# A change to a kernel

A Trainium2 kernel in Tile. Each change is traced through the code before it is run; then its result is given, and at the end why.

## The inputs

From the reference program:

~~~python
D_MODEL = 1024
BATCH = 1
SEQ = 1024
DEPTH = 2
HEAD_DIM = 64
ATTN_HEADS = 8
ATTN_KV_HEADS = 2
ATTN_GROUP = ATTN_HEADS // ATTN_KV_HEADS
WINDOW = 128
ATTN_BLOCK = 128
ROPE_THETA = 10000.0
RET_HEADS = 4
RET_DK = 64
RET_DV = 64
RET_CHUNK = 128
GLA_HEADS = 4
GLA_DK = 32
GLA_DV = 64
GLA_CHUNK = 64
GLA_GATE_RANK = 16
GLA_GATE_NORMALIZER = 16.0
EPS = 1e-6
ATTN_W = ATTN_HEADS * HEAD_DIM
RET_W = RET_HEADS * RET_DV
GLA_W = GLA_HEADS * GLA_DV
D_MIX = ATTN_W + RET_W + GLA_W
IN_SIZES = (
    ATTN_HEADS * HEAD_DIM, ATTN_KV_HEADS * HEAD_DIM, ATTN_KV_HEADS * HEAD_DIM, ATTN_W,
    RET_HEADS * RET_DK, RET_HEADS * RET_DK, RET_HEADS * RET_DV, RET_W,
    GLA_HEADS * GLA_DK, GLA_HEADS * GLA_DK, GLA_HEADS * GLA_DV, GLA_W,
    GLA_GATE_RANK,
)
D_IN = sum(IN_SIZES)
IN_SPLITS = [int(s) for s in np.cumsum(IN_SIZES)[:-1]]
kernel_name = "hymba_style_swa_retention_gla_hybrid"
_drawn_inputs = setup_inputs
def setup_inputs(seed: int = 0) -> dict:
    key = jax.random.key(seed)
    ks = jax.random.split(key, 16)
    f32 = jnp.float32
    x = jax.random.normal(ks[0], (BATCH, SEQ, D_MODEL), f32)
    c = jax.random.normal(ks[1], (BATCH, D_MODEL), f32)
    positions = jnp.broadcast_to(jnp.arange(SEQ, dtype=jnp.int32)[None, :], (BATCH, SEQ))
    w_mod = jax.random.normal(ks[2], (DEPTH, D_MODEL, 3 * D_MODEL), f32) * (0.5 * D_MODEL ** -0.5)
    b_mod = jax.random.normal(ks[3], (DEPTH, 3 * D_MODEL), f32) * 0.01
    pre_norm_gain = 1.0 + 0.02 * jax.random.normal(ks[4], (DEPTH, D_MODEL), f32)
    post_norm_gain = 1.0 + 0.02 * jax.random.normal(ks[5], (DEPTH, D_MODEL), f32)
    w_in = jax.random.normal(ks[6], (DEPTH, D_MODEL, D_IN), f32) * (D_MODEL ** -0.5)
    attn_sinks = 0.5 * jax.random.normal(ks[7], (DEPTH, ATTN_HEADS), f32)
    gla_gate_w = jax.random.normal(ks[8], (DEPTH, GLA_GATE_RANK, GLA_HEADS * GLA_DK), f32) * (GLA_GATE_RANK ** -0.5)
    gla_gate_b = 0.01 * jax.random.normal(ks[9], (DEPTH, GLA_HEADS * GLA_DK), f32)
    gla_norm_gain = 1.0 + 0.02 * jax.random.normal(ks[10], (DEPTH, GLA_DV), f32)
    w_out = jax.random.normal(ks[11], (DEPTH, D_MIX, D_MODEL), f32) * (D_MIX ** -0.5)
    return {"x": x, "c": c, "positions": positions, "w_mod": w_mod, "b_mod": b_mod,
            "pre_norm_gain": pre_norm_gain, "post_norm_gain": post_norm_gain, "w_in": w_in,
            "attn_sinks": attn_sinks, "gla_gate_w": gla_gate_w, "gla_gate_b": gla_gate_b,
            "gla_norm_gain": gla_norm_gain, "w_out": w_out}
def setup_inputs(seed=0):
    import zlib
    import numpy as np
    out = dict(_drawn_inputs(seed))
    spreads = {}
    factors = {'b_mod': 2.88,
     'pre_norm_gain': 3.588,
     'post_norm_gain': 6.445,
     'attn_sinks': 22.73,
     'gla_gate_b': 8.0,
     'gla_norm_gain': 8.0}
    for name, (base, spread) in spreads.items():
        noise = np.random.default_rng([zlib.crc32(name.encode()), seed]).standard_normal(out[name].shape)
        drawn = base * np.exp(spread * noise) if base else spread * noise
        out[name] = __import__('jax').numpy.asarray(drawn.astype(out[name].dtype))
    for name, factor in factors.items():
        out[name] = (out[name] * factor).astype(out[name].dtype)
    return out
~~~

## The kernel

This version passes the check below. Parts that the changes do not touch are left out, as marked.

~~~python
import math
from contextlib import ExitStack
import numpy as np
import concourse.bass as bass
import concourse.tile as tile
from concourse import bass_utils, mybir
from concourse._compat import with_exitstack
F32 = mybir.dt.float32
F32R = mybir.dt.float32r
I32 = mybir.dt.int32
BF16 = mybir.dt.bfloat16
AF = mybir.ActivationFunctionType
ALU = mybir.AluOpType
AX = mybir.AxisListType
P = 128
D = 1024
S = 1024
DEPTH = 2
NT = S // P
NP_ = NT // 2
KT = D // P
# ... lines 22 to 25 left out
D_IN = 3088
UNITS = [
    ("gg", GG), ("rg", RG),
    ("rq", RQ), ("rk", RK), ("rv", RV),
    ("gqk", GQ), ("gv", GV),
    ("kv", AK), ("aq0", AQ), ("aq1", AQ + 256),
# ... lines 32 to 41 stand in the diff
    c["ident"] = np.eye(P, dtype=f)
    i = np.arange(P)
    rope = np.power(f(10000.0), -np.arange(0, 64, 2, dtype=f) / f(64))
    ret = f(1.0) / np.power(f(10000.0), np.arange(32, dtype=f) / f(31))
    freq = np.concatenate([rope, ret]).astype(f)
    c["freq"] = np.broadcast_to(freq, (P, 64)).copy()
# ... lines 48 to 65 left out
CNAMES = list(CONSTS)
@with_exitstack
def trunk(ctx: ExitStack, tc: tile.TileContext, ins, cst, out):
    nc = tc.nc
    V, A, G, T = nc.vector, nc.scalar, nc.gpsimd, nc.tensor
    x_in, c_in, pos_in, w_mod, b_mod, pre_g, post_g, w_in, sinks, gw_in, gb_in, gn_in, w_out = [
# ... lines 72 to 78 stand in the diff
    uid = [0]
    def nm(s):
        uid[0] += 1
        return f"{s}_{uid[0]}"
    def t2(dt=F32):
        return gp.tile([P, 512], dt, tag="t2", name=nm("t2"), bufs=B2)
    def t1(dt=F32):
        return gp.tile([P, 256], dt, tag="t1", name=nm("t1"), bufs=B1)
    def stage():
        return gp.tile([P, 512], F32, tag="st", name=nm("st"), bufs=BST)
    def small(w, dt=F32):
        return gp.tile([P, w], dt, tag="sm", name=nm("sm"), bufs=BS)
    def mm():
        return ps.tile([P, 512], F32, tag="mm", name=nm("mm"), bufs=MMB)
    def aux(dt=F32):
# ... lines 94 to 99 stand in the diff
        if EN[k] == "A":
            A.activation(dst, src, AF.Copy)
        else:
            V.tensor_copy(dst, src)
    def dma(k, dst, src):
        {"S": nc.sync, "A": A, "P": G}[EN[k]].dma_start(dst, src)
# ... lines 106 to 110 left out
    def mult(dst, lhsT, rhs, start, stop, cost=None):
        T.matmul(dst, lhsT, rhs, start=start, stop=stop)
        if cost is not None:
            clk[0] += cost
            return
        n = 1
        for d in rhs.shape[1:]:
            n *= d
        c = n / 2400.0
        if rhs.dtype == F32R:
            c = max(c, 0.107 if lhsT.shape[-1] > 64 else 0.055)
        else:
            c = max(4 * c, 0.21 if n > 2 else 0.03)
        clk[0] += c
# ... lines 125 to 127 left out
    def job(gen):
        jobs.append([clk[0], None, gen])
    def flag(name, lat=0.0):
        flags[name] = clk[0] + lat
# ... lines 132 to 146 left out
    def pump():
        moved = True
        while moved:
            moved = False
            for j in list(jobs):
                r = ready(j)
                if r is not None and r <= clk[0]:
                    step(j)
                    moved = True
                    break
    def await_flag(name):
        while name not in flags or flags[name] > clk[0]:
            pump()
            if name in flags and flags[name] <= clk[0]:
                break
            rs = [r for r in map(ready, jobs) if r is not None]
            if name in flags:
                rs.append(flags[name])
            assert rs, name
            clk[0] = max(clk[0], min(rs))
# ... lines 167 to 173 left out
    ident = cload("ident", eng=A)
    ones = cload("ones", eng=A)
    pos_i = gp.tile([8, P], I32, tag="row", name="posi", bufs=2)
    A.dma_start(pos_i, pos_in.rearrange("o (t p) -> (o t) p", p=P))
    freq = cload("freq", eng=A)
    c_act = cp.tile([P, 8], F32, name="c_act")
    th0 = small(8)
    A.activation(th0, c_nat, AF.Tanh, scale=0.5)
    V.scalar_tensor_tensor(c_act, th0, 1.0, c_nat, ALU.add, ALU.mult)
    V.tensor_scalar(c_act, c_act, 0.5, None, ALU.mult)
    mhalf = cp.tile([P, 4], F32, name="mhalf")
    V.memset(mhalf, -0.5)
    xs = dr.tile([NT, P, D], F32, name="xs")
    mixS = dr.tile([NT, P, 2, KT, P], F32, name="mixS")
    aoS = dr.tile([NT, P, 4, P], F32, name="aoS")
    sgS = dr.tile([NT, P, 256], F32, name="sgS")
    srS = dr.tile([NT, P, 256], F32, name="srS")
    tabS = dr.tile([NP_, P, 2, 256], F32, name="tabS")
    junk = cp.tile([P, 512], BF16, name="junk")
    modc = {}
    modg = {}
    def mod_rows(l, j, eng=nc.sync):
        rows = gp.tile([16, P], F32, tag="row", name=nm("rows"), bufs=2)
        eng.dma_start(rows[0:8, :], b_mod[l:l + 1, j * D:(j + 1) * D].rearrange("o (k p) -> (o k) p", p=P))
        eng.dma_start(rows[8:16, :], pre_g[l:l + 1, :].rearrange("o (k p) -> (o k) p", p=P))
        return rows
    def mod_rows_t(rows, pool=aux):
        pr = pool()
        transp(pr[:, 0:16], rows, ident[0:16, 0:16])
# ... lines 203 to 205 left out
    def mod_cols(l, j, hh, pm, rc):
        res = modc[(l, j)]
        ks = slice(4 * hh, 4 * hh + 4)
        if j == 0:
            V.tensor_tensor(res[:, ks], pm[:, 0:4], rc[:, ks], ALU.add)
# ... lines 211 to 216 left out
    def mod_first(rws, between):
        wv = w_mod[0].rearrange("(p k) n -> p k n", k=KT)
# ... lines 219 to 222 left out
        def finish(hh, row, acc):
            pc = mm()
# ... lines 225 to 228 left out
            ks = slice(4 * hh, 4 * hh + 4)
            col = small(4)
            V.tensor_tensor(col, pc[:, 4:8], rc[1][:, ks], ALU.add)
            V.scalar_tensor_tensor(gain[:, ks], col, 1.0, rc[1][:, 8 + 4 * hh:12 + 4 * hh], ALU.add, ALU.mult)
            V.tensor_tensor(shift[:, ks], pc[:, 0:4], rc[0][:, ks], ALU.add)
# ... lines 234 to 247 stand in the diff
                    V.tensor_scalar(acc, wm[1][:, k], c_act[:, k:k + 1], None, ALU.mult)
                else:
                    mark[2] = V.scalar_tensor_tensor(acc, wm[1][:, k], c_act[:, k:k + 1], acc, ALU.mult, ALU.add)
                mult(pm[0:1, :], c_act[:, k:k + 1], wm[0][:, k], k == 0, k == KT - 1)
                if hh == 0 and k == 3:
                    rc.extend(mod_rows_t(r_) for r_ in rws)
                if late is not None and k == FIN:
                    pump()
                    finish(0, *late)
                    pump()
                between(hh, k)
            A.activation(row, pm[0:1, :], AF.Copy)
            if hh == 0:
                late = (row, acc)
        finish(1, row, acc)
        pump()
    def mod_third(l, j):
        wv = w_mod[l].rearrange("(p k) n -> p k n", k=KT)
        if j < 2:
            mod_tile(l, j)
            rows = mod_rows(l, j)
# ... lines 269 to 273 left out
        for hh in range(2):
            c0 = j * D + 512 * hh
# ... lines 276 to 279 left out
            for k in range(KT):
                wt = stage()
# ... lines 282 to 288 left out
            pm = aux()
# ... lines 290 to 302 left out
    def mod_all(l, js, after=None):
# ... lines 304 to 309 left out
    def cw_consts(scale):
        rest = TWO_PI
        cs = []
        for _ in range(4):
# ... lines 314 to 320 left out
    posr = gp.tile([8, P], F32, tag="t1", name="posr", bufs=B1)
# ... lines 322 to 326 left out
    def tables():
# ... lines 328 to 351 left out
        rv = red.rearrange("p (t k) -> p t k", t=NT)
        sn, cs = sincos[:, :, 0, :], sincos[:, :, 1, :]
        A.activation(cs, rv, AF.Sin, scale=0.5)
        A.activation(sn, rv, AF.Sin)
        V.scalar_tensor_tensor(cs, cs, -2.0, cs, ALU.mult, ALU.mult)
        yield
        V.tensor_scalar(cs, cs, 1.0, None, ALU.add)
    def tables_T():
        for p in range(NP_):
            yield L["tt1"]
            rep_ = t2()
            V.tensor_copy(rep_.rearrange("p (s t h k) -> p s t h k", s=2, t=2, h=4),
                          sincos[:, 2 * p:2 * p + 2, :, 0:32].rearrange("p t s k -> p s t k").unsqueeze(3)
                          .to_broadcast((P, 2, 2, 4, 32)))
            yield L["tt2"]
            pt = aux()
            for i in range(4):
                transp(pt[:, i * P:(i + 1) * P], rep_[:, i * P:(i + 1) * P], ident)
# ... lines 370 to 399 stand in the diff
            sg = st[:, 0:128].rearrange("p (k n) -> p k n", k=KT)
# ... lines 401 to 413 stand in the diff
        for a, b in PASSES:
# ... lines 415 to 421 stand in the diff
            await_flag(("hT", l, t))
# ... lines 423 to 428 stand in the diff
        G.tensor_tensor(r, r, mhalf[:, :w], ALU.pow)
        return r
    def rstd2(ss):
        sst = small(1)
        V.tensor_tensor(sst, ss[:, 0:1], ss[:, 1:2], ALU.add)
        return rstd_of(sst, 1, 1.0 / D, EPS)
    hT = {}
    mark = [None] * 4
    def squares(xt):
        ss = small(2)
        for j in range(2):
            A.activation(junk, xt[j], AF.Square, accum_out=ss[:, j:j + 1])
        return ss
# ... lines 442 to 448 stand in the diff
        for j in range(2):
            if EN[f"xn{j}"] == "A":
                A.activation(xn[j], xt[j], AF.Copy, scale=r)
            else:
                V.tensor_scalar(xn[j], xt[j], r, None, ALU.mult)
        yield 0.5 if early else L["pf1"] if soon else L["pre1"]
        pts = {}
        def turn(j):
            pts[j] = aux()
            for k in range(4):
                transp(pts[j][:, k * P:(k + 1) * P], xn[j][:, k * P:(k + 1) * P], ident)
# ... lines 460 to 463 left out
        for j in range(2):
# ... lines 465 to 471 left out
            hf = t2()
# ... lines 473 to 481 left out
            hi = h[:, 0, 4 * j:4 * j + 4, tt * P:(tt + 1) * P]
            lo = h[:, 1, 4 * j:4 * j + 4, tt * P:(tt + 1) * P]
# ... lines 484 to 491 left out
    def load_x(t, xt, eng_):
        for j in range(2):
            eng_.dma_start(xt[j], x_in[0, t * P:(t + 1) * P, 512 * j:512 * j + 512])
    def pre_first(t):
        xt = [t2(), t2()]
        load_x(t, xt, nc.sync)
        yield L["pf3"] + L["pf2"] * (t - 4)
        yield from pre(0, t, xt)
    def mix_tile(dt=F32R):
        return gp.tile([P, 2, KT, P], dt, tag="mx", name=nm("mx"), bufs=2)
    rws = [mod_rows(0, 0, A), mod_rows(0, 1, A)]
    xe = {}
    for t in range(2):
        xk = gp.tile([P, D], F32, tag=f"kT{t}", name=nm("xk"), bufs=1)
        xe[t] = [xk[:, 512 * j:512 * j + 512] for j in range(2)]
        load_x(t, xe[t], A)
    xm = mix_tile(F32).rearrange("p a k q -> p (a k q)")
    for t in (2, 3):
# ... lines 510 to 516 stand in the diff
            pump()
        elif hh == 0 and k == 5:
            clk[0] += 0.6
            pump()
        elif hh == 1 and k == -1:
            for t in (2, 3):
                load_x(t, xe[t], nc.sync)
    mod_first(rws, between)
    with tc.issue_after(mark[0].ins), tc.issue_after(mark[3].ins):
        for t in (2, 3):
# ... lines 527 to 533 stand in the diff
    causal = cload("causal")
    mask2 = cload("mask2", I32)
    curmask = cload("curmask", I32)
    rmask = cload("rmask")
    hmask = cload("hmask")
# ... lines 539 to 541 left out
    kv = {}
    gat = []
    def new_ga():
        gat.append(gp.tile([P, NT * P], F32, tag="kT1", name=nm("gaT"), bufs=1)[0:32, 0:512])
        G.memset(gat[-1], 1.0)
    stR = cp.tile([P, 2, P], F32, name="stR")
    stG = cp.tile([P, 4, 64], F32, name="stG")
# ... lines 549 to 575 left out
    def rotary(dst, src, nh, t, kind):
        s4 = src.rearrange("p (h c k) -> p h c k", h=nh, c=2)
        sn = sincos[:, t, 0, kind * 32:kind * 32 + 32]
        cs = sincos[:, t, 1, kind * 32:kind * 32 + 32]
        a = t1()
        b = t1()
        a4 = a[:, 0:nh * 64].rearrange("p (h c k) -> p h c k", h=nh, c=2)
        b4 = b[:, 0:nh * 64].rearrange("p (h c k) -> p h c k", h=nh, c=2)
        V.tensor_tensor(a4, s4, cs.unsqueeze(1).unsqueeze(1).to_broadcast((P, nh, 2, 32)), ALU.mult)
        snb = sn.unsqueeze(1).to_broadcast((P, nh, 32))
        V.tensor_tensor(b4[:, :, 0, :], s4[:, :, 1, :], snb, ALU.mult)
        V.tensor_tensor(b4[:, :, 1, :], s4[:, :, 0, :], snb, ALU.mult)
        d4 = dst.rearrange("p (h c k) -> p h c k", h=nh, c=2)
        eng("rot0").tensor_tensor(d4[:, :, 0, :], a4[:, :, 0, :], b4[:, :, 0, :], ALU.subtract)
        eng("rot1").tensor_tensor(d4[:, :, 1, :], a4[:, :, 1, :], b4[:, :, 1, :], ALU.add)
    def new_kv():
        kv.clear()
        kv["kT"] = [gp.tile([P, NT * P], F32R, tag=f"kT{a}", name=nm("kT"), bufs=1) for a in range(2)]
        kv["v"] = {}
# ... lines 595 to 603 stand in the diff
        rotary(kr, pk[:, 0:128], 2, t, 0)
        v = kv["v"]
        v[t] = gp.tile([P, P], F32, tag="va", name=nm("va"), bufs=VDB)
        A.activation(v[t], pk[:, 128:256], AF.Copy)
        yield L["kv1"]
        pt = aux()
# ... lines 610 to 645 stand in the diff
        if t == 0:
            G.memset(sm[:, :, 0:128], -1e30)
        else:
            vd = gp.tile([P, P], F32, tag="vd", name=nm("vd"), bufs=3)
            G.tensor_tensor(vd, kv["v"][t], kv["v"][t - 1], ALU.subtract)
        pss = [aux(), aux()]
# ... lines 652 to 663 stand in the diff
            if t > 0:
                copy("sprev", sv, pv[:, :, 0, :])
            V.copy_predicated(sv, curmask.unsqueeze(1).to_broadcast((P, 2, P)), pv[:, :, n // P - 1, :])
        mx = small(4)
        V.tensor_reduce(mx, sm, AX.X, ALU.max, negate=True)
        sums = small(4)
        for h in range(4):
            A.activation(sm[:, h, :], sm[:, h, :], AF.Exp, bias=mx[:, h:h + 1],
                         accum_out=sums[:, h:h + 1])
        rs = small(4)
        V.reciprocal(rs, sums)
        eng("pn").tensor_tensor(sm[:, :, 0:128], sm[:, :, 0:128], rs.unsqueeze(2).to_broadcast((P, 4, P)), ALU.mult)
        yield L["aq3"]
# ... lines 677 to 692 left out
        ao = t1()
# ... lines 694 to 705 left out
    def head_norm_gate(l, t, po, gate, scale, eps, kt0):
        sq = t1()
        A.activation(sq, po, AF.Square)
        ss = small(4)
# ... lines 710 to 720 left out
    def silu2(pg):
        th = t1()
        A.activation(th, pg, AF.Tanh, scale=0.5)
        sg = t1()
        V.scalar_tensor_tensor(sg, th, 1.0, pg, ALU.add, ALU.mult)
        return sg
    def gla_logits(l, t, pg, pa):
        sg = silu2(pg)
        so = t1()
        eng("gso").tensor_tensor(h4(so), h4(sg), gn5[:, l].unsqueeze(1).to_broadcast((P, 4, 64)), ALU.mult)
        dma("ssg", sgS[t], so)
        ga = small(16)
        A.activation(ga, pa, AF.Copy)
        yield L["gz1"]
        if t >= 4:
            yield (0.0, ("z", l, 0))
        pt = aux()
        transp(pt[0:16, 0:P], ga, ident)
        A.activation(gat[l][0:16, (t % 4) * P:(t % 4 + 1) * P], pt[0:16, 0:P], AF.Copy)
        flag(("ga", l, t), L["gz2"])
    las = {}
    def gla_log(l, i):
        for t in range(4 * i, 4 * i + 4):
            yield (0.0, ("ga", l, t))
        z = aux()
        mult(z, gwt[:, l, :], gat[l], True, True)
        flag(("z", l, i))
        e, la = t2(), t2()
        A.activation(e, z, AF.Abs)
        V.tensor_scalar(la, z, 0.0, None, ALU.min)
        A.activation(e, e, AF.Exp, scale=-1.0)
        A.activation(e, e, AF.Ln, bias=1.0)
        V.tensor_tensor(la, la, e, ALU.subtract)
        V.tensor_scalar(la, la, 1.0 / 16.0, None, ALU.mult)
        las[(l, i)] = la
        flag(("la", l, i), L["gl1"])
# ... lines 757 to 779 left out
        for s, dst in enumerate((dC[:, 0:64], dC[:, 64:192], dC[:, 192:384], dB[:, 256:512])):
# ... lines 781 to 797 left out
    QSC = 32.0 ** -0.5
    def gla_core(l, p, qk, vs):
# ... lines 800 to 807 left out
        q1, k1 = a1[:, 0:256], a1[:, 256:512]
        for s, src in enumerate((dC[:, 0:64], dC[:, 64:192], dC[:, 192:384])):
# ... lines 810 to 825 left out
        for c in range(2):
# ... lines 827 to 832 left out
            for s in range(4):
                for h in range(4):
                    r = slice(32 * h, 32 * h + 32)
                    dst = sp[h][:, 0:P].rearrange("p (b i) -> p b i", i=32)[:, :, 8 * s:8 * s + 8]
# ... lines 837 to 866 left out
    def gla_out(l, t, po):
        gate = t1()
# ... lines 869 to 875 left out
    def ret_core(l, t, q, k, v):
# ... lines 877 to 906 left out
        if t < NT - 1:
# ... lines 908 to 910 left out
            for c in range(2):
                r = slice(64 * c, 64 * c + 64)
                blk = stR[r, :, 64 * c:64 * c + 64]
                V.tensor_tensor(blk, blk, pst[r, 0:256].rearrange("p (j n) -> p j n", j=2)[:, :, 64 * c:64 * c + 64],
                                ALU.add)
            V.tensor_tensor(stR, stR, cdt.unsqueeze(2).to_broadcast((P, 2, P)), ALU.mult)
            flag(("stR", l, t + 1), L["rc4"])
        sg = t1()
        dma("lsr", sg, srS[t])
# ... lines 920 to 929 stand in the diff
        s3 = small(3)
        for u in range(2):
            pm = mm()[:, 0:256]
            w = unit(l, f"o{2 + u}")
            accum(pm, lambda a, k: mixt[:, a, k, :], lambda b, k: w[:, b, k, 0:256])
            c = slice(256 * u, 256 * u + 256)
            A.activation(junk[:, 0:256], pm, AF.Square, accum_out=s3[:, u:u + 1])
            if u == 0:
                V.tensor_tensor(s3[:, 2:3], ss[:, 0:1], s3[:, 0:1], ALU.add)
                V.tensor_tensor(yg[:, c], pm, modg[l][:, 512 + 256 * u:768 + 256 * u], ALU.mult)
        r = rstd2(s3[:, 1:3])
# ... lines 941 to 947 stand in the diff
            dma("lmix", f(mixt[:, a]), mixS[t, :, a])
        return mixt
    def finish(l, t, ss, yg, r=None):
        r = rstd2(ss) if r is None else r
        xt = [t2(), t2()]
        for j in range(2):
            sl = slice(512 * j, 512 * j + 512)
            dma("lx", xt[j], x_in[0, t * P:(t + 1) * P, sl] if l == 0 else xs[t, :, sl])
            V.scalar_tensor_tensor(xt[j], yg[j], r, xt[j], ALU.mult, ALU.add)
            dma("sx", out[0, t * P:(t + 1) * P, sl] if l == DEPTH - 1 else xs[t, :, sl], xt[j])
        yield L["fin1"]
        if l + 1 < DEPTH:
            yield from pre(l + 1, t, xt)
    def table_job():
        yield L["tb1"]
        for _ in tables():
            yield L["tb2"]
        flag("tables", 2.0)
        yield from tables_T()
    def layer(l):
        if l == 0:
            job(table_job())
        new_ga()
        for p in range(NP_):
            last = p == NP_ - 1
            for name in ("gg", "rg"):
                w = unit(l, name)
                for t in (2 * p, 2 * p + 1):
                    pg = mm()
                    if name == "gg":
                        project(pg[:, 0:272], l, t, w, 272)
                        job(gla_logits(l, t, pg[:, 0:256], pg[:, 256:272]))
                    else:
                        project(pg[:, 0:256], l, t, w)
# ... lines 982 to 992 stand in the diff
        for p in range(NP_):
            job(gla_decays(l, p))
        G.memset(stR, 0.0)
        await_flag("tables")
        for p in range(NP_):
            last = p == NP_ - 1
            rr = {}
            for name in ("rq", "rk", "rv"):
                w = unit(l, name)
                for tt in range(2):
                    t = 2 * p + tt
                    pm = mm()
                    project(pm[:, 0:256], l, t, w)
                    src = pm[:, 0:256]
                    if name == "rv":
                        v = t1()
                        copy("rv", v, src)
                        job(ret_core(l, t, rr[("rq", tt)], rr[("rk", tt)], v))
                    else:
# ... lines 1012 to 1107 stand in the diff
            ss = small(2)
            yg = [t2(), t2()]
            for nh in range(2):
                y_half(l, t, nh, mx[t], ss, yg[nh])
            job(finish(l, t, ss, yg))
            pump()
        hold = {}
        for t in range(NT - 2, NT):
            if t + 1 < NT:
# ... lines 1117 to 1123 stand in the diff
                r = y_last(l, hold[t][0], hold[t][1], hold[t][2][1])
            else:
# ... lines 1126 to 1132 stand in the diff
        clk[0] = max(clk[0], min(r for r in map(ready, jobs) if r is not None))
        pump()
# ... lines 1135 to 1146 stand in the diff
    import concourse.bacc as _bacc
    nc = _bacc.Bacc("TRN2", target_bir_lowering=False, num_devices=1)
    arrays, ins, cst = {}, {}, {}
    heads = np.arange(512).reshape(2, 4, 64).transpose(1, 0, 2).reshape(-1)
    icols, orows = np.arange(D_IN), np.arange(D)
    icols[AG:AG + 512], orows[0:512] = AG + heads, heads
    icols[AQ:AQ + 512] = AQ + np.arange(512).reshape(2, 2, 2, 2, 32).transpose(1, 3, 0, 2, 4).reshape(-1)
    inputs = dict(inputs)
    inputs["w_in"] = np.asarray(inputs["w_in"])[:, :, icols]
    inputs["w_out"] = np.asarray(inputs["w_out"])[:, orows, :]
    for name in _INS:
        a = np.ascontiguousarray(inputs[name])
        arrays[f"in_{name}_dram"] = a
        ins[name] = nc.dram_tensor(f"in_{name}_dram", a.shape, mybir.dt.from_np(a.dtype), kind="ExternalInput").ap()
# ... lines 1161 to 1170 left out
~~~

## The check

Each version is built for the chip and then run in the instruction-level simulator with its race detector on. The run must end, and the outputs must be finite and agree with the reference within bounds. A version can fail by a data race, a semaphore race, a deadlock, NaN or inf, wrong values, a read of memory that it has not written, or a refusal by the build. The simulator fills memory that was never written with NaN and refuses most reads of bytes that still belong to an earlier tile. Tile gives a tile its slot at its first write; tiles of one tag take their slots in the order in which the code first writes them, while other ready work may be reordered; a deadlock over slots is found when the kernel is built. The race detector takes semaphore waits and drains, with what follows from them, as order. Queue order serves between TensorE's matmuls and transposes, except in the row-tile case below; on another engine it does not order a compute instruction's write after an earlier compute instruction's read, whatever the distance. It also counts as data races, when nothing orders them, two engines on one PSUM bank and 32-partition quadrant, reads included; two matmuls from different row tiles of one tiling mode into one bank and quadrant; and two Pool instructions in which different Q7 cores both read or both write the same 16 partitions, the cores being counted from each operand's start partition. A wait on an engine's compute instruction covers its earlier compute instructions. Most reads of SBUF or PSUM bytes last written under another tensor's name are refused, padding included.

## Change 1, to the kernel above

~~~diff
--- before.py
+++ after.py
@@ -32,10 +32,16 @@
     ("ag0", AG), ("ag1", AG + 256),
     ("o0", 0), ("o1", 256), ("o2", 512), ("o3", 768),
 ]
-NU = len(UNITS)
-UIDX = {n: i for i, (n, _) in enumerate(UNITS)}
+COLS = dict(UNITS)
 LOG_CLAMP = -24.0
-WIDE = ("gg", "rk", "gv", "aq1", "o0")
+SLOT = KT * 512
+WIDE = 6
+TOK = ((1, 2, 3, 4), (3, 4, 0, 1))
+FREE = ((5, 0), (5, 2))
+PLACE = []
+for _t, (_a, _b) in zip(TOK, FREE):
+    PLACE.append(dict(gg=WIDE, rg=_a, rq=_b, rk=WIDE, rv=_a, gqk=_b, gv=WIDE, kv=_a, aq0=_b, aq1=WIDE,
+                      ag0=_a, ag1=_b, o0=_a, o1=WIDE, o2=_t[0], o3=_t[1]))
 def host_constants():
     f = np.float32
     c = {}
@@ -72,7 +78,7 @@
         ins[n] for n in _INS
     ]
     cp = ctx.enter_context(tc.tile_pool(name="const", bufs=1))
-    bp = ctx.enter_context(tc.tile_pool(name="big", bufs=NP_ + 2))
+    bp = ctx.enter_context(tc.tile_pool(name="big", bufs=1))
     gp = ctx.enter_context(tc.tile_pool(name="work", bufs=2))
     ps = ctx.enter_context(tc.tile_pool(name="psum", bufs=3, space=bass.MemoryType.PSUM))
     dr = ctx.enter_context(tc.tile_pool(name="dram", bufs=1, space=bass.MemoryType.DRAM))
@@ -94,6 +100,13 @@
         return ps.tile([P, 512], dt, tag="aux", name=nm("aux"), bufs=8 - MMB)
     def f(ap):
         return ap.bitcast(F32)
+    arena = bp.tile([P, WIDE * SLOT + 2 * KT * 272], F32R, name="arena")
+    def place(i):
+        if i == WIDE:
+            return arena[:, WIDE * SLOT:].rearrange("p (a k n) -> p a k n", a=2, k=KT)
+        return arena[:, i * SLOT:(i + 1) * SLOT].rearrange("p (a k n) -> p a k n", a=2, k=KT)
+    def both(x, y):
+        return bass.AP(x.tensor, x.offset, [x.ap[0], (y.offset - x.offset, 2), (1, 256)])
     def eng(k):
         return G if EN[k] == "G" else V
     def copy(k, dst, src):
@@ -234,14 +247,16 @@
             flag(("modh", 0, hh), 0.0)
         late = None
         for hh in range(2):
-            wm = [bp.tile([P, KT, 512], F32, name=nm("wm"), tag="big") for _ in range(2)]
+            wr = [arena[:, i * SLOT:(i + 1) * SLOT].rearrange("p (k n) -> p k n", k=KT)
+                  for i in ((5, 3), (4, 0))[hh]]
+            wm = [f(w) for w in wr]
             acc = t2()
             row = gp.tile([1, 512], F32, tag="acc", name=nm("row"), bufs=1)
             pm = mm()
             for k0, k1 in ((0, 2), (2, 4), (4, 6), (6, 7), (7, 8)):
                 for j in range(2):
                     c0 = j * D + 512 * hh
-                    nc.sync.dma_start(wm[j][:, k0:k1, :], wv[:, k0:k1, c0:c0 + 512])
+                    nc.sync.dma_start(wr[j][:, k0:k1, :], wv[:, k0:k1, c0:c0 + 512].bitcast(F32R))
             between(hh, -1)
             for k in range(KT):
                 if k == 0:
@@ -370,30 +385,26 @@
             tb = t2()
             A.activation(tb, pt, AF.Copy, scale=0.125)
             nc.sync.dma_start(tabS[p], tb.rearrange("p (s n) -> p s n", s=2))
-    wtile = {}
-    wnext = [0]
-    def load_unit(gi):
-        l, ui = divmod(gi, NU)
-        name, c0 = UNITS[ui]
+    def unit(l, name):
+        return place(PLACE[l][name])
+    def load(l, name, first=None):
+        if l >= DEPTH:
+            return
+        c0 = COLS[name]
         src = w_out[l] if name[0] == "o" else w_in[l]
-        wide = name in WIDE
-        if wide:
-            wt = bp.tile([P, 2, KT, 272], F32R, name=nm("ww"), tag="wide", bufs=1)
-        else:
-            wt = bp.tile([P, 2, KT, 256], F32R, name=nm("w"), tag="big")
+        wt = unit(l, name)
         sv = src.rearrange("(k p) n -> p k n", p=P)
         for kc in range(KT // 2):
             st = stage().rearrange("p (k n) -> p k n", k=2)
             dma("lw", st, sv[:, 2 * kc:2 * kc + 2, c0:c0 + 256])
             hi = wt[:, 0, 2 * kc:2 * kc + 2, 0:256]
-            if gi == 0:
+            if first == 0:
                 A.activation(hi, st, AF.Copy)
-            elif gi == 1:
+            elif first == 1:
                 V.tensor_copy(hi, st)
             else:
                 copy(f"whi{kc}", hi, st)
-            (G if gi == 0 else eng(f"wlo{kc}")).tensor_tensor(wt[:, 1, 2 * kc:2 * kc + 2, 0:256], st, f(hi), ALU.subtract)
-        wtile[gi] = wt
+            (G if first == 0 else eng(f"wlo{kc}")).tensor_tensor(wt[:, 1, 2 * kc:2 * kc + 2, 0:256], st, f(hi), ALU.subtract)
         if name == "gg":
             gt = wt[:, :, :, 256:272]
             st = t1()
@@ -401,13 +412,6 @@
             nc.sync.dma_start(sg, sv[:, :, GA:GA + 16])
             A.activation(gt[:, 0], sg, AF.Copy)
             V.tensor_tensor(gt[:, 1], sg, f(gt[:, 0]), ALU.subtract)
-    def load_next(n=1):
-        for _ in range(n):
-            if wnext[0] < DEPTH * NU:
-                load_unit(wnext[0])
-                wnext[0] += 1
-    def unit(l, name):
-        return wtile[l * NU + UIDX[name]]
     PASSES = ((0, 0), (1, 0), (0, 1))
     def accum(dst, lhs_of, rhs_of, ks=range(KT)):
         q = 0
@@ -415,7 +419,7 @@
             for k in ks:
                 mult(dst, lhs_of(a, k), rhs_of(b, k), q == 0 and ks[0] == 0, q == 3 * len(ks) - 1 and ks[-1] == KT - 1)
                 q += 1
-                if q % CHUNK == 0:
+                if q % (CHUNK if len(dst.shape) == 2 else CHUNK // 2 + 1) == 0:
                     pump()
     def project(dst, l, t, w, n=256, ks=range(KT)):
         if ks[-1] == KT - 1:
@@ -423,6 +427,10 @@
         c = slice((t % 2) * P, (t % 2) * P + P)
         h = hT[(l, t // 2)]
         accum(dst, lambda a, k: h[:, a, k, c], lambda b, k: w[:, b, k, 0:n], ks)
+    def project_T(pm, l, hf, w, c):
+        h0, h1 = hT[(l, 2 * hf)], hT[(l, 2 * hf + 1)]
+        accum(pm.rearrange("p (s n) -> p s n", s=2), lambda a, k: w[:, a, k, c:c + P],
+              lambda b, k: both(h0[:, b, k, :], h1[:, b, k, :]))
     def rstd_of(ss, w, scale, eps):
         r = small(w)
         V.tensor_scalar(r, ss, scale, eps, ALU.mult, ALU.add)
@@ -442,7 +450,7 @@
     def pre(l, t, xt, early=False, soon=False):
         p, tt = divmod(t, 2)
         if tt == 0:
-            hT[(l, p)] = bp.tile([P, 2, KT, 256], F32R, name=nm("hT"), tag="big")
+            hT[(l, p)] = place(TOK[l][p])
         h = hT[(l, p)]
         r = rstd2(squares(xt))
         xn = [t2(), t2()] if l else xt
@@ -510,7 +518,7 @@
         xe[t] = [xm[:, 1024 * (t - 2) + 512 * j:1024 * (t - 2) + 512 * j + 512] for j in range(2)]
     def between(hh, k):
         if hh == 0 and k == -1:
-            load_next()
+            load(0, "gg", 0)
         elif hh == 0 and k == 3:
             for t in range(2):
                 job(pre(0, t, xe[t], True))
@@ -527,7 +535,7 @@
             job(pre(0, t, xe[t], soon=True))
         pump()
     with tc.issue_after(mark[0].ins), tc.issue_after(mark[1].ins):
-        load_next()
+        load(0, "rg", 1)
     for t in range(4, NT):
         job(pre_first(t))
     pump()
@@ -595,9 +603,10 @@
     def split(hi, lo, src):
         A.activation(hi, src, AF.Copy)
         V.tensor_tensor(lo, src, f(hi), ALU.subtract)
-    def split_later(hi, lo, src, name):
+    def split_later(mq, q, name):
         yield L["aq6"]
-        split(hi, lo, src)
+        for j in range(2):
+            split(mq[:, 0, j], mq[:, 1, j], q[j])
         flag(name, L["aq2"])
     def attn_kv(l, t, pk):
         kr = t1()[:, 0:P]
@@ -610,36 +619,36 @@
         transp(pt[:, 0:P], kr, ident)
         split(kv["kT"][0][:, t * P:(t + 1) * P], kv["kT"][1][:, t * P:(t + 1) * P], pt[:, 0:P])
         flag(("kT", l, t), L["kv2"])
-    def attn_rot(l, p, g, pm):
-        x = pm.rearrange("p (c n) -> p c n", c=2)
-        tab = t2()
-        nc.sync.dma_start(tab.rearrange("p (s n) -> p s n", s=2), tabS[p])
-        if p % 2 == 0:
-            kv["mq"] = mix_tile().rearrange("p a k q -> p (a k q)")
-        hi, lo = (kv["mq"][:, 1024 * (p % 2) + 512 * a:1024 * (p % 2) + 512 * a + 512] for a in range(2))
-        u, w = t2(), t2()
-        uv = u.rearrange("p (c n) -> p c n", c=2)
-        wv = w.rearrange("p (c n) -> p c n", c=2)
-        V.tensor_tensor(uv, x, tab[:, 256:512].unsqueeze(1).to_broadcast((P, 2, 256)), ALU.mult)
+    def attn_rot(l, hf, g, w_):
+        sn, cs = t2(), t2()
+        for s, d in ((0, sn), (1, cs)):
+            nc.sync.dma_start(d.rearrange("p (s n) -> p s n", s=2),
+                              tabS[2 * hf:2 * hf + 2, :, s, :].rearrange("s p n -> p s n"))
+        u, w = [t2(), t2()], [t2(), t2()]
         for c in range(2):
-            V.tensor_tensor(wv[:, c], x[:, 1 - c], tab[:, 0:256], ALU.mult)
-        V.tensor_tensor(uv[:, 0], uv[:, 0], wv[:, 0], ALU.subtract)
-        V.tensor_tensor(uv[:, 1], uv[:, 1], wv[:, 1], ALU.add)
+            pm = mm()
+            project_T(pm, l, hf, w_, c * P)
+            V.tensor_tensor(u[c], pm, cs, ALU.mult)
+            V.tensor_tensor(w[1 - c], pm, sn, ALU.mult)
+            pump()
+        V.tensor_tensor(u[0], u[0], w[0], ALU.subtract)
+        V.tensor_tensor(u[1], u[1], w[1], ALU.add)
         q = w
-        qv = q.rearrange("p (j n) -> p j n", j=2)
-        A.activation(q, u, AF.Copy)
         for j in range(2):
+            A.activation(q[j], u[j], AF.Copy)
             for r in range(2):
                 dst, src = 64 * r + 32 * (1 - j), 64 * r + 32 * j
-                dma("qst", qv[dst:dst + 32, j], uv[src:src + 32, 1 - j])
-        kv[(p, g)] = hi, lo
-        job(split_later(hi, lo, q, ("q", l, p, g)))
+                dma("qst", q[j][dst:dst + 32], u[1 - j][src:src + 32])
+        mq = mix_tile().rearrange("p a k q -> p (a k q)").rearrange("p (a j n) -> p a j n", a=2, j=2)
+        kv[(hf, g)] = mq
+        job(split_later(mq, q, ("q", l, hf, g)))
     def attn_run(l):
-        for g in range(2):
-            for t in range(NT):
-                yield (L["aq1"], ("q", l, t // 2, g))
-                yield (0.0, ("kT", l, t))
-                job(attn_q(l, t, g, kv[(t // 2, g)]))
+        for hf in range(2):
+            for g in range(2):
+                for t in range(4 * hf, 4 * hf + 4):
+                    yield (L["aq7" if hf else "aq1"], ("q", l, hf, g))
+                    yield (0.0, ("kT", l, t))
+                    job(attn_q(l, t, g, kv[(hf, g)]))
     def attn_q(l, t, g, q):
         sm = gp.tile([P, 4, 129], F32, tag="smx", name=nm("smx"), bufs=SMB)
         V.tensor_copy(sm[:, :, 128], sink8[:, l, 4 * g:4 * g + 4])
@@ -652,12 +661,14 @@
         n = P if t == 0 else 2 * P
         cols = slice((t + 1) * P - n, (t + 1) * P)
         for j in range(2):
-            qc = slice(256 * j + P * (t % 2), 256 * j + P * (t % 2) + P)
+            qc = slice(P * (t % 4), P * (t % 4) + P)
             for i, (a, b) in enumerate(PASSES):
                 for r in range(2):
                     rr = slice(64 * r, 64 * r + 64)
-                    mult(pss[r][:, j * n:(j + 1) * n], q[a][rr, qc], kv["kT"][b][rr, cols],
+                    mult(pss[r][:, j * n:(j + 1) * n], q[rr, a, j, qc], kv["kT"][b][rr, cols],
                          i == 0, i == 2, n / 4600.0)
+        if t % 4 == 3:
+            flag(("s", l, t // 4, g))
         for r in range(2):
             pv = pss[r][:, 0:2 * n].rearrange("p (j c n) -> p j c n", j=2, n=P)
             sv = sm[:, r:4:2, 0:128]
@@ -920,10 +931,9 @@
         yield from head_norm_gate(l, t, po[:, 0:256], sg, 4.0 / 64.0, 4.0 * EPS, 4)
     def y_half(l, t, nh, mixt, ss, yg):
         pm = mm()
-        for u in range(2):
-            w = unit(l, f"o{2 * nh + u}")
-            accum(pm[:, u * 256:(u + 1) * 256],
-                  lambda a, k: mixt[:, a, k, :], lambda b, k: w[:, b, k, 0:256])
+        w0, w1 = unit(l, f"o{2 * nh}"), unit(l, f"o{2 * nh + 1}")
+        accum(pm.rearrange("p (s n) -> p s n", s=2),
+              lambda a, k: mixt[:, a, k, :], lambda b, k: both(w0[:, b, k, 0:256], w1[:, b, k, 0:256]))
         A.activation(junk, pm, AF.Square, accum_out=ss[:, nh:nh + 1])
         V.tensor_tensor(yg, pm, modg[l][:, 512 * nh:512 * nh + 512], ALU.mult)
     def y_last(l, mixt, ss, yg):
@@ -941,7 +951,11 @@
         V.tensor_tensor(yg[:, c], pm, modg[l][:, 768:1024], ALU.mult)
         return r
     def load_mix(l, t):
-        for kt0 in (0, 2, 4, 6):
+        if t < 2:
+            await_flag(("s", l, 1, t))
+        for k in range(4):
+            await_flag(("mix1", l, t, k))
+        for kt0 in (4, 6):
             await_flag(("mix", l, t, kt0))
         mixt = mix_tile()
         for a in range(2):
@@ -982,11 +996,11 @@
                         dma("ssr", srS[t], silu2(pg[:, 0:256]))
                     pump()
                 if last:
-                    load_next()
+                    load(l, "rk" if name == "gg" else "rv")
             if p % 2:
                 job(gla_log(l, p // 2))
             if l == 0 and p == 0:
-                load_next()
+                load(l, "rq")
         job(mod_all(l, (2,)))
         if l + 1 < DEPTH:
             job(mod_all(l + 1, (1, 0), ("mod", l, 2)))
@@ -1012,96 +1026,97 @@
                         rr[(name, tt)] = ret_rot(t, src, qdec if name == "rq" else kdec)
                     pump()
                 if last:
-                    load_next()
+                    load(l, {"rq": "gqk", "rk": "gv", "rv": "kv"}[name])
         G.memset(stC, 0.0)
         gla_tiles()
-        for p in range(NP_):
-            last = p == NP_ - 1
-            w = unit(l, "gqk")
-            h = hT[(l, p)]
-            qk = t2()
+        qks = {}
+        vs = {}
+        def do_gqk(hf, kk):
             pm = mm()
-            for kk in range(2):
-                accum(pm[:, kk * 256:(kk + 1) * 256], lambda a, k: w[:, a, k, kk * P:(kk + 1) * P],
-                      lambda b, k: h[:, b, k, :])
-            A.activation(qk[:, 0:256], pm[:, 0:256], AF.Copy, scale=QSC)
-            copy("gk", qk[:, 256:512], pm[:, 256:512])
+            project_T(pm, l, hf, unit(l, "gqk"), kk * P)
+            for p in (2 * hf, 2 * hf + 1):
+                if not kk:
+                    qks[p] = t2()
+                d, x = qks[p][:, 256 * kk:256 * kk + 256], pm[:, 256 * (p % 2):256 * (p % 2) + 256]
+                if kk:
+                    copy("gk", d, x)
+                else:
+                    A.activation(d, x, AF.Copy, scale=QSC)
             pump()
-            if last:
-                load_next()
-            w = unit(l, "gv")
-            vs = []
+            if hf and kk:
+                load(l, "aq0")
+        def do_gv(p):
             for t in (2 * p, 2 * p + 1):
                 pm = mm()
-                project(pm[:, 0:256], l, t, w)
-                v = t1()
-                copy("gv", v, pm[:, 0:256])
-                vs.append(v)
+                project(pm[:, 0:256], l, t, unit(l, "gv"))
+                vs[t] = t1()
+                copy("gv", vs[t], pm[:, 0:256])
                 if t % 2:
-                    job(gla_core(l, p, qk, vs))
+                    job(gla_core(l, p, qks[p], (vs[t - 1], vs[t])))
                 pump()
-            if last:
-                load_next()
-        new_kv()
-        w = unit(l, "kv")
-        for t in range(NT):
-            pk = mm()
-            project(pk[:, 0:256], l, t, w)
-            job(attn_kv(l, t, pk))
-            pump()
-        load_next()
+            if p == NP_ - 1:
+                load(l, "aq1")
+        def do_kv(p):
+            if p == 0:
+                new_kv()
+            for t in (2 * p, 2 * p + 1):
+                pk = mm()
+                project(pk[:, 0:256], l, t, unit(l, "kv"))
+                job(attn_kv(l, t, pk))
+                pump()
+        do_gqk(0, 0)
+        do_gqk(0, 1)
+        do_gv(0)
+        do_gqk(1, 0)
+        do_gv(1)
+        do_gqk(1, 1)
+        do_gv(2)
+        do_kv(0)
+        do_gv(3)
+        for p in range(1, NP_):
+            do_kv(p)
+        load(l, "ag0")
         job(attn_run(l))
-        for g in range(2):
-            w = unit(l, f"aq{g}")
-            for p in range(NP_):
-                h = hT[(l, p)]
-                pk = mm()
-                for c in range(2):
-                    accum(pk[:, 256 * c:256 * c + 256], lambda a, k: w[:, a, k, c * P:(c + 1) * P],
-                          lambda b, k: h[:, b, k, :])
-                attn_rot(l, p, g, pk)
-                pump()
-            load_next()
-        kcq = "p (k c q) -> p k c q"
-        pieces = [(p, g) for g in range(2) for p in range(NP_)]
-        got = {}
         mx = {}
-        def fetch(i):
-            p, g = pieces[i]
-            for t in (2 * p, 2 * p + 1):
-                await_flag(("ao", l, t, g))
-            got[i] = t2()
-            aov = got[i].rearrange(kcq, k=2, c=2)
-            for c in range(2):
-                dma("lao", aov[:, :, c, :], aoS[2 * p + c, :, 2 * g:2 * g + 2, :])
-        for i, (p, g) in enumerate(pieces):
-            h = hT[(l, p)]
-            w = unit(l, f"ag{g}")
-            pm = mm()
-            for kk in range(2):
-                accum(pm[:, kk * 256:(kk + 1) * 256], lambda a, k: w[:, a, k, kk * P:(kk + 1) * P],
-                      lambda b, k: h[:, b, k, :])
-            for n in range(len(got), min(i + 1 + AHEAD, len(pieces))):
-                fetch(n)
-            if i == len(pieces) - MIXAT:
-                mx[0] = load_mix(l, 0)
-            ao = got[i]
+        def rows(d, hf, *i):
+            return d[(slice(4 * hf, 4 * hf + 4), slice(None)) + i].rearrange("t p q -> p t q")
+        def gate(g, hf, kk, pm):
+            k = 2 * g + kk
             th = t2()
             A.activation(th, pm, AF.Tanh, scale=0.5)
             V.scalar_tensor_tensor(th, th, 1.0, pm, ALU.add, ALU.mult)
+            for t in range(4 * hf, 4 * hf + 4):
+                yield (0.0, ("ao", l, t, g))
+            ao = t2()
+            dma("lao", ao.rearrange("p (t q) -> p t q", t=4), rows(aoS, hf, k))
+            yield L["ag1"]
             V.scalar_tensor_tensor(ao, th, 0.5, ao, ALU.mult, ALU.mult)
             mh, ml = t2(F32R), t2(F32R)
             copy("mg", mh, ao)
             eng("mgl").tensor_tensor(ml, ao, f(mh), ALU.subtract)
             for a, m in ((0, mh), (1, ml)):
-                mv = f(m).rearrange(kcq, k=2, c=2)
-                for c in range(2):
-                    dma(f"sm{a}", mixS[2 * p + c, :, a, 2 * g:2 * g + 2, :], mv[:, :, c, :])
-            for t in (2 * p, 2 * p + 1):
-                flag(("mix", l, t, 2 * g), L["lay1"])
-            pump()
-            if (p == NP_ - 1 and g == 0) or (p < 2 and g == 1):
-                load_next()
+                dma(f"sm{a}", rows(mixS, hf, a, k), f(m).rearrange("p (t q) -> p t q", t=4))
+            for t in range(4 * hf, 4 * hf + 4):
+                flag(("mix1", l, t, k), L["lay1"])
+        for hf in range(2):
+            for g in range(2):
+                attn_rot(l, hf, g, unit(l, f"aq{g}"))
+                pump()
+                if hf:
+                    load(l, ("ag1", "o1")[g])
+        for hf in range(2):
+            for g in range(2):
+                for kk in range(2):
+                    pm = mm()
+                    project_T(pm, l, hf, unit(l, f"ag{g}"), kk * P)
+                    job(gate(g, hf, kk, pm))
+                    pump()
+                if hf and not g:
+                    load(l, "o0")
+            if not hf:
+                load(l, "o2")
+                load(l, "o3")
+        mx[0] = load_mix(l, 0)
         await_flag(("mod", l, 2))
         for t in range(NT - 2):
             mx[t + 1] = load_mix(l, t + 1)
@@ -1117,7 +1132,8 @@
                 mx[t + 1] = load_mix(l, t + 1)
             hold[t] = (mx[t], small(2), [t2(), t2()])
             y_half(l, t, 0, hold[t][0], hold[t][1], hold[t][2][0])
-        load_next(2)
+        load(l + 1, "gg")
+        load(l + 1, "rg")
         for t in range(NT - 2, NT):
             r = None
             if t == NT - 1:
@@ -1126,7 +1142,7 @@
                 y_half(l, t, 1, hold[t][0], hold[t][1], hold[t][2][1])
             job(finish(l, t, hold[t][1], hold[t][2], r))
             pump()
-        load_next(1)
+        load(l + 1, "rq")
     for l in range(DEPTH):
         layer(l)
     while jobs:
@@ -1135,12 +1151,10 @@
 B2, B1, BS, BST, MMB, SMB = 10, 8, 11, 5, 3, 3
 EN = {"qst": "S", "smh": "S", "sml": "S", "sm0": "S", "sm1": "S", "lao": "S", "sao": "S", "lmix": "S", "ssg": "S", "lsg": "S", "ssr": "S", "lsr": "A", "lx": "S", "sx": "A", "lw": "S", "lwm": "S", "whi0": "V", "whi1": "A", "whi2": "A", "whi3": "A", "wlo0": "V", "wlo1": "G", "wlo2": "V", "wlo3": "G", "xn0": "V", "xn1": "V", "hlo0": "G", "hlo1": "V", "rot0": "V", "rot1": "V", "rdec": "V", "kslo": "V", "qslo": "V", "vlo": "G", "kT": "A", "qT": "A", "sprev": "A", "pn": "G", "pf0": "A", "aoc": "A", "hng": "V", "mh": "A", "gso": "V", "mg": "V", "mgl": "V", "rT": "A", "rv": "A", "gv": "A", "gk": "A", "ak0": "V", "ak1": "V", "ak2": "V", "ak3": "V", "kd0": "G", "kd1": "G", "kd2": "G", "kx1": "G", "kx2": "G", "kx3": "V", "kx4": "V", "qb": "G", "stx": "V"}
 TURN_ACT = ((2,), (0, 3))
-L = {"tt1": 8.0, "tt2": 2.6, "tb1": 24.5, "tb2": 0.75, "pf3": 12.0, "pf1": 7.0, "pf2": 4.16, "mod1": 10.6, "mod2": 4.0, "mod3": 14.0, "mod4": 20.69, "mod5": 3.36, "mod6": 0.85, "pre1": 7.44, "kv1": 3.1, "kv2": 1.92, "aq1": 6.0, "aq2": 3.0, "aq6": 6.0, "aq3": 14.0, "aq4": 7.73, "aq5": 4.0, "hn1": 8.12, "hn2": 1.97, "gz1": 7.0, "gz2": 8.97, "gl1": 4.35, "gd3": 15.9, "gc1": 0.56, "gc2": 5.75, "gc3": 1.5, "gc4": 2.5, "gc6": 0.86, "gc5": 0.65, "rc1": 0.8, "rc2": 1.09, "rc3": 2.16, "rc4": 1.27, "fin1": 8.09, "lay1": 1.83}
+L = {"tt1": 8.0, "tt2": 2.6, "tb1": 24.5, "tb2": 0.75, "pf3": 12.0, "pf1": 7.0, "pf2": 4.16, "mod1": 10.6, "mod2": 4.0, "mod3": 14.0, "mod4": 20.69, "mod5": 3.36, "mod6": 0.85, "pre1": 7.44, "kv1": 3.1, "kv2": 1.92, "aq1": 6.0, "aq7": 7.5, "ag1": 2.5, "aq2": 3.0, "aq6": 6.0, "aq3": 14.0, "aq4": 7.73, "aq5": 4.0, "hn1": 8.12, "hn2": 1.97, "gz1": 7.0, "gz2": 8.97, "gl1": 4.35, "gd3": 15.9, "gc1": 0.56, "gc2": 5.75, "gc3": 1.5, "gc4": 2.5, "gc6": 0.86, "gc5": 0.65, "rc1": 0.8, "rc2": 1.09, "rc3": 2.16, "rc4": 1.27, "fin1": 8.09, "lay1": 1.83}
 CHUNK = 7
 VDB = 8
 FIN = 1
-AHEAD = 1
-MIXAT = 2
 _INS = ["x", "c", "positions", "w_mod", "b_mod", "pre_norm_gain", "post_norm_gain", "w_in", "attn_sinks",
         "gla_gate_w", "gla_gate_b", "gla_norm_gain", "w_out"]
 def kernel(**inputs):
~~~

### Trace

1. Hunks in order.
- Constants: `UNITS` indices become `PLACE`: fixed slots 0..5 of `SLOT` = 4096 elements, plus `WIDE` = 6.
- Pools: `big` becomes `bufs=1` with one F32R `arena`; `place` and `both` are new.
- `mod_first`: `wm` moves into arena slots (5, 3), then (4, 0); its DMA now has float32r on both sides.
- `load_unit` becomes `load(l, name, first)`; `accum` changes its pump interval; `project_T` is new; `pre` takes `hT` from `TOK`.
- `attn_rot` works on halves of 512 tokens (six `t2`, one `mx`); `attn_q` indexes `q[rr, a, j, qc]` and sets flag `s`.
- `y_half` uses `both`; `load_mix` waits on `s` and `mix1`.
- `layer` reorders gqk, gv and kv, turns the gating into `gate` jobs, and moves the loads.
- `aq7` and `ag1` are added; `AHEAD` and `MIXAT` go.

2. Space. The old `big` was 6 buffers of 16384 B plus a wide tile of 2*8*272*4 = 17408 B, 115712 B in all. The arena is 6*4096 + 4352 = 28928 elements, also 115712 B. No growth.

3. Does a load overwrite live data in layer 0? `TOK[0]` is 1, 2, 3, 4, with a = 5 and b = 0.
- `mod_first` hh 0 uses 5 and 3, hh 1 uses 4 and 0. Tokens 0..3 go to 1 and 2. Tokens 4..7 (slots 3, 4) come from `job(pre_first(t))`, traced after `mod_first(rws, between)`; so does rg (slot 5).
- gg to rk to gv to aq1 to o1 in WIDE, rg to rv to kv to ag0 to o0 in 5, and rq to gqk to aq0 to ag1 in 0: each load stands after its predecessor's last `project`. aq0 loads after `do_gqk(1, 1)`, aq1 after `do_gv(3)`, ag0 after the last `do_kv`.
- o2 and o3 take slots 1 and 2 under `if not hf:`, after all gates of half 0; half 1 reads 3 and 4. Closed.

4. Does layer 1 collide with the end of layer 0? `TOK[1]` is 3, 4, 0, 1. Tokens 0..3 land in 3 and 4, and tokens 4, 5 in 0, all dead after the last gate. Tokens 6, 7 land in slot 1, which holds o2, still read by `y_last` for t = 7. `finish(6)` yields 8.09 and `pre` a further 7.44, while `y_last` advances the clock by 2*24*0.107, about 5.1. The writes are traced after the reads. gg and rg reload WIDE and 5 after the `nh` 0 halves, and rq reloads slot 2 after o3's last read. Closed.

5. Are the `both` operands legal? For `h0`, `h1` the step is 4096 in either layer (slots 1,2; 3,4; 3,4; 0,1). For o0, o1 at b = 1, k = 7: 24576 + 2176 + 1904 - (20480 + 2048 + 1792) = 4336 elements. This is positive, fits 16 bits and stays in the 28928-element row. The output is 2*256 fp32, exactly one bank, and now one accumulation group per bank. The AP's tensor is the F32R arena, so the dtype holds.

6. Rotation. Old: u0 = x0 cs - x1 sn, u1 = x1 cs + x0 sn. New: `w[1 - c]` = pm_c * sn, so w[0] = x1 sn and w[1] = x0 sn. The quadrant moves keep source and destination. `tabS[..., s, :]` gives sn for s = 0, cs for s = 1. `qc` = P*(t % 4) matches the 512-token layout. Values agree.

7. Can the `mx` slots cycle? First writes go mq(0,0), mq(0,1), mq(1,0), mq(1,1), mix 0, mix 1. mq(1,0) waits for the score matmuls of t = 0..3, which take no `mx`. `await_flag(("s", l, 1, t))` puts the reads of mq(1,0) and mq(1,1) before mix 0 and mix 1. No cycle.

8. Can the `t2` slots cycle? Eight gates may hold `th`, with two `ao` making ten. The gate's `V.scalar_tensor_tensor(ao, th, ...)` frees `th` before `mh`. For `ml` the next gate's same instruction frees its own `th` and needs no `ml`. The `th` tiles wait on attention, whose printed lines use `smx`, `sm`, `t1` and `aux`. `qks` holds up to four `t2` beside `gla_core`, whose allocations are left out. No printed cycle.

9. `gate` data. `rows(aoS, hf, k)` is [P, 4, P], matching (t q). `mixS` is written per k with flags `mix1`, which `load_mix` awaits for k = 0..3, plus `mix` 4 and 6. Every byte read is written.

10. The weight DMA: `nc.sync.dma_start(wr[j][:, k0:k1, :], wv[:, k0:k1, c0:c0 + 512].bitcast(F32R))`. The destination view is of the F32R `arena`. Is it a plain copy because both dtypes read F32R? The Trainium skill's page on DMA says not: a float32r source is read as float32, so a float32r destination always counts as a cast, a cast during DMA belongs to the GpSimd queue only, and this is enforced at build time. Here the issuer is `nc.sync`. The old lines wrote an F32 tile from F32 DRAM.

11. Do other DMAs meet the same rule? `load_mix` writes `f(mixt[:, a])`, and `gate` stores `f(m)`: float32 on both sides. `load` stages through the F32 `stage()` tile and writes F32R with engine instructions. Only the `mod_first` DMA has a float32r destination, and it is met unconditionally in the first `hh` pass. `wm = [f(w) for w in wr]` makes only the readers F32.

12. Weighing. Slot lifetimes, strides, rotation and flags close on printed lines. The one open fault is the float32r destination on the sync queue, met at trace time on every schedule, before any simulation. The doubt is whether the builder compares the two equal tags and lets the copy through; the stated rule says it does not. Forecast: a refusal by the build at that DMA.

Verdict before the run: the build refuses it (chance of passing: 42 in 100).

### Result

The version was refused by the build.

~~~text
ValueError: only gpsimd can initiate dmas that cast (dtypes that differ, or float32r to float32r), but attempted to cast in_=AP(tensor=DRamTensorHandle(name='in_w_mod_dram', shape=VecI64([2, 1024, 3072]), dtype=dt.float32r, base_partition=0, manual_sbuf_range=None, manual_base_name=None, donated_from=None), offset=0, ap=[[24576, 128], [3072, 2], [1, 512]], const_val=None, runtime_checks=(), dep_tracking_offset=None) to out=AP(tensor=Tile(name='arena_71', shape=VecI64([128, 28928]), dtype=dt.float32r, base_partition=0, manual_sbuf_range=None, manual_base_name=None, donated_from=None), offset=20480, ap=[[28928, 128], [512, 2], [1, 512]], const_val=None, runtime_checks=(), dep_tracking_offset=None)
  line 1182, in kernel: trunk(tc, ins, cst, out)
  line 532, in trunk: mod_first(rws, between)
  line 259, in mod_first: nc.sync.dma_start(wr[j][:, k0:k1, :], wv[:, k0:k1, c0:c0 + 512].bitcast(F32R))
~~~

## Trying a fix

Step 10 found this fault. The message's `in_w_mod_dram` and `arena_71`, both `dt.float32r`, are its source and destination on `nc.sync`; offset 20480 is 5*4096, slot 5, so `hh` 0, `j` 0. The copy needs float32 on both sides; `wm[j]` already is that view.

~~~diff
--- before.py
+++ after.py
@@ -257,5 +257,5 @@
                 for j in range(2):
                     c0 = j * D + 512 * hh
-                    nc.sync.dma_start(wr[j][:, k0:k1, :], wv[:, k0:k1, c0:c0 + 512].bitcast(F32R))
+                    nc.sync.dma_start(wm[j][:, k0:k1, :], wv[:, k0:k1, c0:c0 + 512])
             between(hh, -1)
             for k in range(KT):
~~~

Both sides of the `mod_first` load become float32, so nothing is cast and the sync queue may issue it; bytes, slots and readers stay the same. `load_mix` already fills F32R tiles through `f`. No tile is added. The refusal came early in the trace, so everything after it is untried: the hand-built `both` operands, the arena's dependencies, and the `t2` and `mx` slots, whose left-out users could still form a deadlock. Passing is somewhat likelier than not. Chance of passing: 60 in 100.

The patched version was refused by the build.

~~~text
DOES NOT COMPILE: [INTERNAL_ERROR] [NCC_INLA001] Unhandled exception with message: === BIR verification failed ===
Reason: Instruction output is consumed by FP32r matmult I-392 but is not rounded to FP32r
Instruction: I-121
Opcode: DMACopy
Instruction Source: (DMACopy: I-121)Source Kernel "kernel:"File "kernel.py",line 259
Output index: 0
Argument AP:
Access Pattern: [[28928,128],[512,2],[1,512]]
Offset: 20480
Memory Location: {arena_71}@SB<0,33728>(128x115712)#Internal DebugInfo: <arena_71||[128, 28928]>
[cut]
~~~

### A second try, on top of the first

The first fault is gone, but the first patch fell short: a second rule forbids the copy with float32 on both sides. The message is cut, yet complete in its reason: DMACopy I-121, line 259, writes offset 20480 (slot 5) of `arena_71` unrounded, and FP32r matmult I-392 consumes that location. The earlier kernel gave `wm` F32 tiles of its own in tag `big`, whose bytes F32R tiles reused later, and passed, so names rather than addresses likely decide. The change's `wr = [arena[...]]` put raw weights and F32R operands under one name. A repair has to separate the names without further space. One F32 tile of 4*4096 elements, 65536 B, shares the arena's single slot of 115712 B. A casting DMA on GpSimd would round `w_mod` instead.

~~~diff
--- before.py
+++ after.py
@@ -101,5 +101,5 @@
     def f(ap):
         return ap.bitcast(F32)
-    arena = bp.tile([P, WIDE * SLOT + 2 * KT * 272], F32R, name="arena")
+    arena = bp.tile([P, WIDE * SLOT + 2 * KT * 272], F32R, name="arena", tag="big")
     def place(i):
         if i == WIDE:
@@ -247,8 +247,8 @@
             flag(("modh", 0, hh), 0.0)
         late = None
+        wall = bp.tile([P, 4 * SLOT], F32, name="wall", tag="big")
         for hh in range(2):
-            wr = [arena[:, i * SLOT:(i + 1) * SLOT].rearrange("p (k n) -> p k n", k=KT)
-                  for i in ((5, 3), (4, 0))[hh]]
-            wm = [f(w) for w in wr]
+            wm = [wall[:, i * SLOT:(i + 1) * SLOT].rearrange("p (k n) -> p k n", k=KT)
+                  for i in (2 * hh, 2 * hh + 1)]
             acc = t2()
             row = gp.tile([1, 512], F32, tag="acc", name=nm("row"), bufs=1)
~~~

The raw weights get their own name, and the arena then has only engine writes in F32R. `wall` is written before `gg`, so it takes the slot first; the arena waits for its last read. The printed readers of `wall` need nothing from the arena, while `gg` and the early `pre` jobs must wait, holding `st`, `aux` and `t2` tiles. A deadlock there, or an untried later part of the change, remains the risk; passing is somewhat likelier than not. Chance of passing: 57 in 100.

The patched version passed the check.

The run confirms that a separate F32 tile satisfies the build; it was not run on a chip. That names rather than addresses decide is an inference, which the pass supports: `wall` and the arena share one slot. In the first patched version `load(0, "rg", 1)` rewrites slot 5 before any printed FP32r matmult reads it, so the refusal does not show that a matmult would have read raw weights. The fault is cured with more order than needed: all of `arena` waits for the last read of `wall`, though `wall` takes 65536 of 115712 B. The load of `gg` and the first `hT` writes beside `mod_first` are given up. The try's "only engine writes" is not shown in full: `load` writes by engine on printed lines, but the `hT` writes in `pre` are left out.

## Why change 1 failed

Two rules decide. The first is in the refusal and on the Trainium skill's DMA page: a float32r source is read as float32, so a float32r destination always casts, and a cast belongs to GpSimd. Two float32r sides therefore do not make a plain copy, and `f` in `wm = [f(w) for w in wr]` changes only what the compute instructions read.

The second comes from BIR verification: with exceptions such as `load_mix`'s copy, what an instruction writes into a tile that FP32r matmults use, whichever bytes of it they read, must be rounded to FP32r by that instruction. A float32 copy from `in_w_mod_dram` rounds nothing. The rule does not refuse every float32 DMA into an F32R tile, because `load_mix` fills one through `f` and passes; on the printed lines of `gate` its source `mixS` is written from values already rounded in `mh` and `ml`. The writes for `mix` 4 and 6 are left out, and how the build accepts this copy is not shown.

Before the change `wm` was an F32 tile filled from F32 DRAM and read by float32 instructions, so neither rule applied. `wall` restores that.

On a chip. The build refuses this version, so no program exists and nothing reaches a chip.

The trace in hindsight. The forecast was right: step 10 decided it. Step 11's "Only" covers the printed DMAs, since `cload` and others are left out. Step 12's doubt about equal tags is settled by "or float32r to float32r"; the first try met a second refusal, over unrounded data in the arena, which no step weighed.

Recounted, 115712 B, the step of 4336 elements and the 5.1 clock advance hold. Step 8's list of attention's tags omits `vd`, which `attn_q` takes; it is not a `t2` slot, so the point stands. The patched version ran steps 4 to 9 and passed. Of step 3, the places of `wm` in slots 5, 3, 4 and 0 were not run, because `wall` replaces them.

To carry over. When a buffer that a DMA fills is moved into a float32r tile, check the destination dtype, the issuing queue and whether the data is rounded: bitcasting the source to float32r does not make it a plain copy, only GpSimd may issue that cast, and a float32 view of the tile can still be refused where FP32r matmuls use it.
